# Forward pass of an attention, convolution and MLP layer stack

A Trainium2 kernel in Tile, and a series of changes to it. Each change is traced through the code, then its result is given.

The activations stay in SBUF as eight [128, 576] tiles, 512 prompt and 64 sample tokens, and each layer works on them in two halves of 256 and 320 columns. Every large product is split into high and low F32R parts, and `mm3` accumulates three matmuls per 128-row chunk in a one-bank PSUM tile of tag `mm`. The evacuations of the input projections multiply by the normalisation factor on the Vector engine, while the Scalar engine applies the table functions and makes the high parts. Generators yield parts, each a list of `Product` objects and an evacuation, which `finish` or a fixed step list consumes. Tile places the semaphores and the slots, and inside `manual_schedule` the named engines run in the order of the code.

## The inputs

The reference program's inputs, by name, type and shape:

~~~text
x_prompt: float32 [1, 512, 1024]
x_sample: float32 [1, 64, 1024]
cache_attn_k: float32 [2, 1, 128, 4, 64]
cache_attn_v: float32 [2, 1, 128, 4, 64]
state_conv: float32 [1, 1, 30, 1024]
state_ffn_conv: float32 [4, 1, 2, 5632]
rel_bias_table: float32 [32, 16]
norm_gain: float32 [4, 4, 1024]
attn_w_qkv: float32 [2, 1024, 1536]
attn_b_qkv: float32 [2, 1536]
attn_w_o: float32 [2, 1024, 1024]
attn_b_o: float32 [2, 1024]
attn_sinks: float32 [2, 16]
conv_w_pw1: float32 [1, 1024, 2048]
conv_b_pw1: float32 [1, 2048]
conv_w_dw: float32 [1, 31, 1024]
conv_b_dw: float32 [1, 1024]
conv_ln_g: float32 [1, 1024]
conv_ln_b: float32 [1, 1024]
conv_w_pw2: float32 [1, 1024, 1024]
conv_b_pw2: float32 [1, 1024]
cmlp_w_in: float32 [1, 1024, 4096]
cmlp_b_in: float32 [1, 4096]
cmlp_ln_g: float32 [1, 2048]
cmlp_ln_b: float32 [1, 2048]
cmlp_w_s: float32 [1, 4, 128, 128]
cmlp_b_s: float32 [1, 4, 128]
cmlp_w_out: float32 [1, 2048, 1024]
cmlp_b_out: float32 [1, 1024]
ffn_w_up: float32 [4, 1024, 5632]
ffn_w_dw: float32 [4, 3, 5632]
ffn_b_dw: float32 [4, 5632]
ffn_w_down: float32 [4, 2816, 1024]
~~~

## The kernel

This version passes the check below. Parts that the changes do not touch are left out, as marked.

~~~python
from contextlib import ExitStack
import concourse.bass as bass
import concourse.tile as tile
from concourse import mybir
from concourse.masks import make_identity
from concourse._compat import with_exitstack
F32 = mybir.dt.float32
F32R = mybir.dt.float32r
I32 = mybir.dt.int32
AF = mybir.ActivationFunctionType
ALU = mybir.AluOpType
AX = mybir.AxisListType
PSUM = bass.MemoryType.PSUM
DRAM = bass.MemoryType.DRAM
P = 128
D = 1024
KD = 8
NT = 576
HALF = ((0, 256), (256, 320))
FF = 2816
NF = 22
NEG = -1.0e30
APART = 1
CPACKS = (4, 4, 4, 4, 4, 4, 4, 4)
CORDER = (
# ... lines 26 to 34 left out
AORDER = (
# ... lines 36 to 56 left out
BORDER = {
# ... lines 58 to 100 left out
FTAIL = 8
MLAG = 2
LTAIL = 3
LNLAG = 2
OUTER = 3
SP1 = 2
EV = 3
OPART = 3
FLAG = 2
POOLW = 2
WCUT = 512
LT = 384
BUCKETS = {
# ... lines 114 to 131 left out
):
    nc = tc.nc
    V, S, G, T = nc.vector, nc.scalar, nc.gpsimd, nc.tensor
    def pool(name, bufs=1, **kw):
        return ctx.enter_context(tc.tile_pool(name=name, bufs=bufs, **kw))
# ... lines 137 to 149 left out
    def mm_tile(name):
        return mmp.tile([P, 512], F32, tag="mm", name=name)
    def ms_tile(name):
        return msp.tile([P, 512], F32, tag="ms", name=name)
    def h_tile(name, dt=F32R):
        return hp.tile([P, NT], dt, tag="h", name=name)
    def b_tile(name, shape, dt=F32):
        return bp.tile(shape, dt, tag="b", name=name)
    def u_tile(name, shape, dt=F32):
        return up.tile(shape, dt, tag="ub", name=name)
    def w_tile(name, shape, dt=F32):
        return wp.tile(shape, dt, tag="t", name=name)
    def dram(ap, off, dims):
        return bass.AP(ap.tensor, ap.offset + off, dims)
    ident = cp.tile([P, P], F32, tag="ident", name="ident")
    make_identity(nc, ident)
    ident4 = cp.tile([P, 32], F32, tag="ident4", name="ident4")
# ... lines 167 to 169 left out
    ones = cp.tile([P, P], F32, tag="ones", name="ones")
    G.memset(ones, 1.0)
    thirty2 = cp.tile([P, 1], F32, tag="thirty2", name="thirty2")
    G.memset(thirty2, 1.0 / 32)
    def columns(name, pieces, n, tile_pool=None, tag="ct", bufs=2):
        pt = ms_tile(f"{name}_ps")
        ct = (tile_pool or sp).tile([P, n], F32, tag=tag, bufs=bufs, name=name)
        at, group, used, stage = 0, [], 0, None
        cuts = []
        for src, rows in pieces:
            done = 0
            while done < rows:
                take = min(rows - done, P - used)
                cuts.append((src, done, take, at, used))
                done += take
                used += take
                if used == P:
                    at, used = at + P, 0
        starts = sorted({c[3] for c in cuts})
        for a in starts:
            stage = w_tile(f"{name}_r{a}", [P, P])
            m = 0
            for src, done, take, at_, used_ in cuts:
                if at_ == a:
                    to = stage[used_ : used_ + take]
                    if len(src.shape) == 3:
                        to = to.rearrange("r (a b) -> r a b", a=src.shape[1])
                    nc.sync.dma_start(to, src[done : done + take])
                    m = max(m, used_ + take)
            T.transpose(pt[:, a : a + m], stage[:m], ident[:m, :m])
        S.copy(ct, pt[:, :n])
        return ct
    def gain(i, s, t):
        c = (i * 4 + s) * 8 + t
        return gains[0][:, c : c + 1]
    def weights(name, load, shape, eng=V):
# ... lines 206 to 208 left out
        st = stp.tile([P, 1024], F32, tag="st", name=f"{name}_f")
        names = " ".join("abc"[: len(shape)])
        sizes = dict(zip("abc", shape))
        view = (lambda t: t[:, :n].rearrange(f"p ({names}) -> p {names}", **sizes))
        load(view(st))
        hi = whp.tile([P, 1024], F32R, tag="wh", name=f"{name}_h")
        lo = wlp.tile([P, 1024], F32R, tag="wl", name=f"{name}_l")
        for a in range(0, n, WCUT):
            e = min(n, a + WCUT)
            S.copy(hi[:, a:e], st[:, a:e])
            def low(eng=eng or V, a=a, e=e):
                eng.tensor_tensor(lo[:, a:e], st[:, a:e], hi[:, a:e].bitcast(F32), ALU.subtract)
# ... lines 221 to 226 left out
    def lo_eng(n):
        return V if n >= POOLW else None
    def rows_cols(w, k0, nk, c0, ncol):
        return w[k0 * P : (k0 + nk) * P, c0 : c0 + ncol].rearrange("(k p) c -> p k c", p=P)
    def wload(name, w, k0, nk, c0, ncol, eng=V):
        def load(st):
            nc.sync.dma_start(st, rows_cols(w, k0, nk, c0, ncol))
        return weights(name, load, [nk, ncol], eng)
    def mm3(ps, items, start=0, stop=None):
        n = len(items)
        for i in range(start, n if stop is None else stop):
            (lh, ll), (rh, rl) = items[i]
            T.matmul(ps, lh, rh, start=(i == 0), stop=False)
            T.matmul(ps, lh, rl, start=False, stop=False)
            T.matmul(ps, ll, rh, start=False, stop=(i == n - 1))
    def bank(name, m=P, n=512):
        made = []
        def get():
            if not made:
                made.append(mm_tile(name)[:m, :n])
            return made[0]
        return get
    class Product:
        def __init__(self, bank, items, w=0):
            self.bank, self.items, self.w = bank, items, w
        def all(self):
            mm3(self.bank(), self.items)
        def early(self, k):
            l, r = self.items[k]
            T.matmul(self.bank(), l[0], r[0], start=(k == 0), stop=False)
            T.matmul(self.bank(), l[self.w], r[1 - self.w], start=False, stop=False)
        def late(self):
            for k, (l, r) in enumerate(self.items):
                T.matmul(self.bank(), l[1 - self.w], r[self.w], start=False, stop=(k == len(self.items) - 1))
        def step(self, k):
            mm3(self.bank(), self.items, k, k + 1)
    def finish(parts):
        for part in parts:
            if part:
                for product in part[0]:
                    product.all()
                part[1]()
    def rsqrt_steps(name, ps, n, scale, eps):
        def narrow(tag, dt=F32):
            return sp.tile([P, 5], dt, tag=f"rq_{tag}", name=f"{name}_{tag}")[:, :n]
        v, b = narrow("v"), narrow("b", I32)
        y = b.bitcast(F32)
        t, u, z, w, o, s1, s2 = (narrow(tag) for tag in ("t", "u", "z", "w", "o", "s1", "s2"))
        return o, [
            lambda: V.tensor_scalar(v, ps, scale, eps, ALU.mult, ALU.add),
            lambda: V.tensor_scalar(b, v.bitcast(I32), -0.5, 1597463007.0, ALU.mult, ALU.add),
            lambda: V.tensor_tensor(t, y, y, ALU.mult),
            lambda: V.scalar_tensor_tensor(u, t, -0.5 * 0.375, v, ALU.mult, ALU.mult),
            lambda: V.scalar_tensor_tensor(z, u, 1.5 * 0.375, y, ALU.add, ALU.mult),
            lambda: V.tensor_tensor(s1, z, z, ALU.mult),
            lambda: V.scalar_tensor_tensor(s2, s1, 1.0 / 0.375**2, v, ALU.mult, ALU.mult),
            lambda: V.scalar_tensor_tensor(w, s2, 10.0 / 3.0, s2, ALU.subtract, ALU.mult),
            lambda: V.scalar_tensor_tensor(o, w, 5.0, z, ALU.add, ALU.mult),
        ]
    def rsqrt(*args):
        o, steps = rsqrt_steps(*args)
        for step in steps:
            step()
        return o
    class RowSums:
        def __init__(self, name, hf, ps=None):
            self.ps, self.hf, self.first = ms_tile(f"{name}_c") if ps is None else ps, hf, True
        def add(self, parts, last, weight=None):
            columns = [(0, P, 0, 0), (0, P, 1, P)] + [(0, 64, 2, 256), (64, 64, 2, 192)] * self.hf
            ops = [(t, c) for t in parts for c in columns]
            for q, (t, (o, m, j, a)) in enumerate(ops):
                T.matmul(self.ps[o : o + m, j : j + 1], t[:, a : a + m], (ones if weight is None else weight)[:, :1], start=self.first, stop=(last and q >= len(ops) - 1 - self.hf))
                self.first = False
        def all(self, parts):
            self.add(parts, True)
            return self.ps[:, : 2 + self.hf]
    def spread(name, r, hf, ps=None, upper=False):
        ps = ms_tile(f"{name}_b") if ps is None else ps
        for j in range(2):
            T.matmul(ps[:, j * P : (j + 1) * P], r[:, j : j + 1].to_broadcast([P, P]), ident, start=True, stop=True)
        if hf == 1:
            a = 64 * upper
            T.matmul(ps[:, 256:320], r[a : a + 64, 2:3].to_broadcast([64, P]), ident[a : a + 64, a : a + 64], start=True, stop=True)
        return ps[:, : HALF[hf][1]]
    def half(t, hf):
        a, n = HALF[hf]
        return t[:, a : a + n]
    class Squares:
        def __init__(self, name, acc, hf, apart, new=w_tile):
            self.name, self.acc, self.hf, self.apart, self.new = name, half(acc, hf), hf, apart, new
            self.n, self.parts, self.rows = 0, [self.acc], None
        def add(self, src, eng=None):
            def square(q):
                if eng:
# ... lines 321 to 333 left out
        def begin(self):
            self.rows = RowSums(self.name, self.hf)
            self.rows.add(self.parts[:-1], False)
            self.parts = self.parts[-1:]
        def sums(self):
            self.rows = self.rows or RowSums(self.name, self.hf)
            return self.rows.all(self.parts)
        @property
        def ps(self):
            return self.rows.ps
    class BankSums:
        def __init__(self, name, acc, hf, new, tag=ms_tile):
            self.name, self.acc, self.hf, self.new, self.tag = name, half(acc, hf), hf, new, tag
            self.n, self.parts, self.ps = 0, [], None
        def add(self, src):
            q = self.new(f"{self.name}_sq{self.n + len(self.parts)}", [P, 320])[:, : HALF[self.hf][1]]
            S.activation(q, src, AF.Square)
            self.parts.append(q)
        def flush(self):
# ... lines 353 to 358 left out
            self.parts = []
        def copy(self):
            S.copy(self.acc, self.ps[:, : HALF[self.hf][1]])
        def sums(self):
            rows = RowSums(self.name, self.hf, self.ps)
            rows.add([self.acc], True, thirty2)
            return self.ps[:, : 2 + self.hf]
    x = [xp.tile([P, NT], F32, tag=f"x{t}", name=f"x{t}") for t in range(KD)]
    class Norm:
        def __init__(self, i, s):
# ... lines 369 to 373 left out
            self.acc = cp.tile([P, NT], F32, tag="accx", name=f"{n}_acc")
            self.R = cp.tile([P, NT], F32, tag="R", name=f"{n}_R")
            self.r, self.sq = [None, None], [None, None]
        def high(self, t, hf):
            S.activation(half(self.hi[t], hf), half(x[t], hf), AF.Copy, scale=gain(self.i, self.s, t))
        def low(self, t, hf):
            V.scalar_tensor_tensor(half(self.lo[t], hf), half(x[t], hf), gain(self.i, self.s, t), half(self.hi[t], hf).bitcast(F32), ALU.mult, ALU.subtract)
# ... lines 381 to 387 left out
        def rms_steps(self, hf):
            self.r[hf], steps = rsqrt_steps(f"{self.name}_{hf}", self.sq[hf].sums(), 2 + hf, 1.0 / D, 1e-6)
            return steps
        keep = False
        def spread(self, hf):
            S.copy(half(self.R, hf), spread(f"{self.name}_{hf}", self.r[hf], hf, self.sq[hf].ps))
        def stats(self, hf):
            for step in self.rms_steps(hf):
                step()
            self.spread(hf)
        def pair(self, k, hf):
            return half(self.hi[k], hf), half(self.lo[k], hf)
        def products(self, w, hf):
            return [((w[0][:, k], w[1][:, k]), self.pair(k, hf)) for k in range(KD)]
        def tokens(self, k, a, n):
            return self.hi[k][:, a : a + n], self.lo[k][:, a : a + n]
    class Output:
        def __init__(self, i, s, bias=None):
# ... lines 406 to 408 left out
            acc = cp.tile([P, NT], F32, tag="accy", name=f"{self.name}_acc")
# ... lines 410 to 412 left out
        def psum(self, m, hf):
            return mm_tile(f"{self.name}_p{m}_{hf}")[:, : HALF[hf][1]]
        def evacuate(self, m, hf, ps, first, last, square=True):
            ys = half(self.y[m], hf)
            if not first:
                V.tensor_tensor(ys, ps, ys, ALU.add)
            elif self.bias is not None:
                S.activation(ys, ps, AF.Identity, bias=self.bias[:, m : m + 1])
            else:
                S.copy(ys, ps)
            if last and square:
                self.sq[hf].add(ys)
                if self.final:
                    S.activation(ys, ys, AF.Copy, scale=gain(self.i, self.s, m))
        def scale_steps(self, hf):
            self.r[hf], steps = rsqrt_steps(f"{self.name}_{hf}", self.sq[hf].sums(), 2 + hf, 1.0 / D, 1e-6)
            return steps
        def block(self, name, wchunk, per, kt, first, last, tail=4, m0=0):
            for m0 in range(m0, KD, per):
                wh, wl = wchunk(m0)
                nk = wh.shape[1]
                def items(m, hf):
                    c = (m - m0) * P
                    return [((wh[:, k, c : c + P], wl[:, k, c : c + P]), kt(k, hf)) for k in range(nk)]
                for hf in range(2):
                    for m in range(m0, m0 + per):
                        if hf and last and m0 >= KD - tail:
                            self.left.append((m, items(m, hf)))
                            continue
                        ps = self.psum(m, hf)
                        mm3(ps, items(m, hf))
                        self.evacuate(m, hf, ps, first, last)
            self.first = first
        def late(self):
            def run(m, items):
                ps = self.psum(m, 1)
                mm3(ps, items)
                return lambda **kw: self.evacuate(m, 1, ps, self.first, True, **kw)
            return [lambda u=u: run(*u) for u in self.left]
    CONV_ENGINES = {mybir.EngineType.Activation, mybir.EngineType.DVE, mybir.EngineType.Pool, mybir.EngineType.PE}
    def run_all(steps):
        while steps:
            steps.pop(0)()
    ENGINES = {mybir.EngineType.DVE, mybir.EngineType.PE}
    def between(out, n, begun):
        kind = "f" if out.s == 3 else "v" if out.i % 3 == 1 else "x"
        kind += "f" if n.s == 2 else "avm"[n.i % 3]
        late, evacuations = out.late(), {}
        lows, parts, chains, rb = {}, [[], []], {}, {}
        at = {}
        def part(hf, j):
            made = parts[hf]
            while sum(len(p[0]) for p in made) <= j:
                made.append(next(begun[len(made)]))
            return [q for p in made for q in p[0]][j]
        def times(*key):
            k = at[key] = at.get(key, -1) + 1
            return k
        def load(i):
            n0 = len(pending)
            next(begun[i // 2])
            lows[i] = pending[n0:]
            del pending[n0:]
# ... lines 476 to 535 left out
    def after(out):
        xo = {}
        def turned(name, src, b, c):
            n = 128 if b < 4 else 64
            pt = mm_tile(name)
            for t in range(4):
                T.transpose(pt[:n, t * P : (t + 1) * P], src[c * 4 + t][:, b * P : b * P + n], ident)
            return pt[:n]
        def turn(b, c):
            xo[b, c] = b_tile(f"xo{b}_{c}", [P, 512])[: 128 if b < 4 else 64]
            S.copy(xo[b, c], turned(f"xo{b}_{c}_p", x, b, c))
# ... lines 547 to 584 left out
    def fetch_x():
        pieces = {}
        for b in range(5):
            n = 128 if b < 4 else 64
            src = x_prompt[0, b * P : (b + 1) * P] if b < 4 else x_sample[0]
            for c in range(2):
                pieces[b, c] = b_tile(f"xin{b}{c}", [P, 512])
        def start(blocks):
            for b in blocks:
                n = 128 if b < 4 else 64
                src = x_prompt[0, b * P : (b + 1) * P] if b < 4 else x_sample[0]
                for c in range(2):
                    nc.sync.dma_start(pieces[b, c][:n], src[:, c * 512 : (c + 1) * 512])
        return pieces, start
    def turn_x(pieces, blocks):
        for b in blocks:
            n = 128 if b < 4 else 64
            for c in range(2):
                pt = mm_tile(f"xt{b}_{c}")
                for t in range(4):
                    T.transpose(pt[:, t * P : t * P + n], pieces[b, c][:n, t * P : (t + 1) * P], ident[:n, :n])
                for t in range(4):
                    (V.tensor_copy if t % 2 else S.copy)(x[c * 4 + t][:, b * P : b * P + n], pt[:, t * P : t * P + n])
    FBLK = ((0, 2), (2, 4), (6, 4), (10, 4), (14, 4), (18, 4))
    def ffn(i):
        wd = ffn_w_dw[i].rearrange("w (c p) -> (w c) p", p=P)
        bd = ffn_b_dw[i].rearrange("(c p) -> c p", p=P)
        st = state_ffn_conv[i, 0].rearrange("w (c p) -> (w c) p", p=P)
        ct = columns(f"f{i}_ct", [(wd, 132), (bd, 44), (st, 88)], 264).rearrange("p (s c) -> p s c", c=44)
        fo = sp.tile([P, 2, 2, 44], F32, tag="fo", bufs=1, name=f"f{i}_fo")
        yield
        a_hi, a_lo = {}, {}
        w_up, w_down = ffn_w_up[i], ffn_w_down[i]
        def pair(p):
            n = f"f{i}_{p}"
            ws = []
            for q in range(2):
                ws.append(wload(f"{n}_w{q}", w_up, 0, KD, q * FF + p * P, P, lo_eng(p)))
                yield
            ub = []
            def begin():
                for q in range(2):
                    c = q * NF + p
                    ub.append(up.tile([P, 580], F32, tag="ub", name=f"{n}_ub{q}"))
                    G.memset(ub[q][:, 0:2], 0.0)
                    G.tensor_copy(ub[q][:, 514:516], ct[:, 4:6, c])
            for hf in range(2):
                ps = [bank(f"{n}_p{hf}{q}", n=HALF[hf][1]) for q in range(2)]
                def evacuate(hf=hf, ps=ps):
                    if hf == 0:
                        begin()
                    for q in range(2):
                        b = 2 + hf * 256
                        V.tensor_tensor(ub[q][:, b : b + 256], ps[q]()[:, :256], h.R[:, hf * 256 : hf * 256 + 256], ALU.mult)
                        if hf == 1:
                            V.tensor_tensor(ub[q][:, 516:580], ps[q]()[:, 256:320], h.R[:, 512:576], ALU.mult)
                yield [Product(ps[q], h.products(ws[q], hf)) for q in range(2)], evacuate
            cv = [None, None]
            for q in range(2):
                c = q * NF + p
                G.tensor_copy(fo[:, 0, :, c], ub[q][:, 512:514])
                G.tensor_copy(fo[:, 1, :, c], ub[q][:, 578:580])
                y = w_tile(f"{n}_c{q}", [P, 578])
                S.activation(y, ub[q][:, 2:580], AF.Identity, bias=ct[:, 3, c : c + 1], scale=ct[:, 2, c : c + 1])
                V.scalar_tensor_tensor(y, ub[q][:, 1:579], ct[:, 1, c : c + 1], y, ALU.mult, ALU.add)
                V.scalar_tensor_tensor(y, ub[q][:, 0:578], ct[:, 0, c : c + 1], y, ALU.mult, ALU.add)
                cv[q] = y
            S.activation(cv[0], cv[0], AF.Gelu_apprx_tanh)
            am = w_tile(f"{n}_a", [P, NT])
            V.tensor_tensor(am[:, 0:512], cv[0][:, 0:512], cv[1][:, 0:512], ALU.mult)
            V.tensor_tensor(am[:, 512:576], cv[0][:, 514:578], cv[1][:, 514:578], ALU.mult)
            a_hi[p] = b_tile(f"{n}_ah", [P, NT], F32R)
            a_lo[p] = b_tile(f"{n}_al", [P, NT], F32R)
            S.copy(a_hi[p], am)
            V.tensor_tensor(a_lo[p], am, a_hi[p].bitcast(F32), ALU.subtract)
        def block(b):
            k0, nk = FBLK[b]
            last = b == len(FBLK) - 1
            def wchunk(m0):
                return wload(f"f{i}_d{b}_{m0}", w_down, k0, nk, m0 * P, 256)
            def kt(k, hf):
                return half(a_hi[k0 + k], hf), half(a_lo[k0 + k], hf)
            out.block(f"f{i}_b{b}", wchunk, 2, kt, b == 0, last, tail=FTAIL)
        h = Norm(i, 2)
        begun = [pair(p) for p in range(2)]
        yield h, begun
        out = Output(i, 3)
        b = 0
        for p in range(NF):
            finish(begun[p] if p < 2 else pair(p))
            if b < len(FBLK) - 2 and p == sum(FBLK[b]) - 1 + FLAG:
                block(b)
                b += 1
        while b < len(FBLK):
            if b == len(FBLK) - 1:
                yield
            block(b)
            b += 1
        yield out
        for s, dst in ((0, p_ffn_conv), (1, s_ffn_conv)):
            pt = ms_tile(f"f{i}_fo{s}")
            T.transpose(pt[:88, :P], fo[:, s].rearrange("p t c -> p (t c)"), ident)
            rows = sp.tile([88, P], F32, tag="forow", bufs=1, name=f"f{i}_fr{s}")
            S.copy(rows, pt[:88, :P])
            nc.sync.dma_start(dst[i, 0].rearrange("w (c p) -> (w c) p", p=P), rows)
    rel = []
    def relative_bias():
        if rel:
            return rel[0]
        table = cp.tile([32, 16], F32, tag="table", name="table")
        nc.sync.dma_start(table, rel_bias_table)
        oh = b_tile("onehot_sb", [32, LT])
        nc.sync.dma_start(oh, onehot)
        pb = ms_tile("bias_ps")
        T.matmul(pb[:16, :LT], table, oh, start=True, stop=True)
        bsb = b_tile("bias_sb", [16, LT])
        S.mul(bsb, pb[:16, :LT], 8.0)
        bias_1 = dp.tile([16, LT], F32, tag="bias1", name="bias_1")
        nc.sync.dma_start(bias_1, bsb)
        bias_r = dp.tile([P, 16 * LT], F32, tag="biasr", name="bias_r")
        nc.sync.dma_start(bias_r, bass.AP(bias_1.tensor, bias_1.offset, [[0, P], [1, 16 * LT]]))
        rel.append(bias_r)
        return bias_r
    def attention(i, j, late=False):
# ... lines 709 to 713 left out
        ct = sp.tile([P, 18], F32, tag="ct", name=f"{n}_ct")
        vb = sp.tile([P, 256], F32, tag="mix", name=f"{n}_vb")
        sink = sp.tile([P, 2, 16], F32, tag="sink", name=f"{n}_sink")
        nsink = sp.tile([P, 2, 16], F32, tag="nsink", name=f"{n}_nsink")
        vt = [b_tile(f"{n}_v{c}", [P, 2, 256]) for c in range(3)]
        ks = b_tile(f"{n}_ks", [P, 2, 192])
        def constants():
            rows = w_tile(f"{n}_rows", [18, P])
            for p in range(2):
                nc.sync.dma_start(rows[p * 4 : p * 4 + 4].rearrange("g (s d) -> g s d", s=2), qb[p])
# ... lines 724 to 747 left out
        def project(name, w, hf, bias, prompt, sample):
            ps = bank(name, n=HALF[hf][1])
            def evacuate():
                for dst, a, e in ((prompt, 0, 256), (sample, 256, 320))[: 1 + hf]:
                    V.tensor_tensor(dst, ps()[:, a:e], h.R[:, hf * 256 + a : hf * 256 + e], ALU.mult)
                    S.activation(dst, dst, AF.Identity, bias=bias)
            return Product(ps, h.products(w, hf)), evacuate
        kt = [b_tile(f"{n}_k{p}", [P, 512]) for p in range(2)]
        def key(p, hf):
            return project(f"{n}_kp{p}{hf}", wk[p], hf, ct[:, 8 + p : 9 + p], kt[p][:, hf * 256 : hf * 256 + 256], ks[:, p, 128:192])
        vtok = lambda b: vt[b // 2][:, b % 2] if b < 4 else vt[2][:64, 0]
        def value(b):
            m = 128 if b < 4 else 64
            ps = bank(f"{n}_vp{b}", m, 256)
            def evacuate():
                r = h.r[b // 2] if b < 4 else h.r[1]
                c = b % 2 if b < 4 else 2
                V.scalar_tensor_tensor(vtok(b), ps(), r[:m, c : c + 1], vb[:m], ALU.mult, ALU.add)
            return Product(ps, [(h.tokens(k, b * P, m), (wv[k // 4][0][:, k % 4], wv[k // 4][1][:, k % 4])) for k in range(KD)], 1), evacuate
        def together(parts):
            products, evacuations = zip(*parts)
            return products, lambda: [e() for e in evacuations]
# ... lines 770 to 801 left out
        def split(key, *args):
            n0 = len(pending)
            ws[key] = weights(*args, None)
            lows[key] = pending[n0:]
            del pending[n0:]
        def query_weights(p, g):
            def load(st):
                for s in range(2):
                    c = p * 512 + s * 256 + g * 64
                    nc.sync.dma_start(st[:, :, s * 64 : s * 64 + 64], rows_cols(w_qkv, 0, KD, c, 64))
# ... lines 812 to 820 left out
        def parts_of(p, g, hf):
            return ((qt[p, g][:, hf * 256 : hf * 256 + 256], 0, 256), (qs[:, p, g], 256, 320))[: 1 + hf]
# ... lines 823 to 854 left out
        class Unit:
# ... lines 856 to 864 left out
            def next(self, kind):
                k = self.at.get(kind, 0)
                self.at[kind] = k + 1
                return k
            def sc(self, j):
                return self.st[j // 2][:, j % 2, : self.nk]
            def narrow(self, tag):
                return sp.tile([P, 4], F32, tag=tag, bufs=3, name=f"{self.name}_{tag}")[:, : self.nh]
            def by_s(self, t):
                return t if self.smp else t.rearrange("p (s c) -> p s c", s=2)
            def of_sink(self, t):
                if self.smp:
                    return t[:, 1, 0:8].rearrange("p (a s c) -> p a s c", a=2, s=2)[:, self.p, :, self.c]
                return t[:, 0].rearrange("p (a s g) -> p a s g", a=2, s=2)[:, self.p, :, 2 * self.c : 2 * self.c + 2]
# ... lines 879 to 895 left out
            def maxima(self):
                j, ps, bias = self.left.pop(0)
                V.tensor_tensor_reduce(out=self.sc(j), in0=ps, in1=bias, scale=0.125, scalar=NEG, op0=ALU.add, op1=ALU.max, accum_out=self.mx[:, j : j + 1])
            def shift(self):
                self.nm, self.es = self.narrow("nm"), self.narrow("es")
                V.scalar_tensor_tensor(self.by_s(self.nm), self.by_s(self.mx), -1.0, self.of_sink(nsink), ALU.mult, ALU.min)
                V.tensor_tensor(self.by_s(self.es), self.of_sink(sink), self.by_s(self.nm), ALU.add)
# ... lines 903 to 907 left out
            def exp_sink(self):
                S.activation(self.es, self.es, AF.Exp)
            def reciprocals(self):
                self.ri = self.narrow("ri")
                V.tensor_tensor(self.es, self.es, self.den, ALU.add)
                V.reciprocal(self.ri, self.es)
            def scale_vector(self):
                j = 2 * self.next("a")
                V.tensor_scalar(self.sc(j), self.sc(j), self.ri[:, j : j + 1], None, ALU.mult)
            def scale_gpsimd(self):
                j = 2 * self.next("g") + 1
                G.tensor_tensor(self.sc(j), self.sc(j), self.ri[:, j : j + 1].to_broadcast([P, self.nk]), ALU.mult)
            def turn(self):
                k, nh = self.next("T"), self.nh
                if k == 0:
# ... lines 923 to 928 left out
            def keep(self):
                k, nh = self.next("P"), self.nh
                pp, kn = self.turned[k]
                pT = up.tile([P, 512], F32, tag="ub", name=f"{self.name}_pt{k}")
# ... lines 933 to 945 left out
            def columns(self, kind):
                q = self.next(kind)
                w = 64 if self.smp else P
                return (self.p, 2 * self.c + q), self.po[:, q * w : (q + 1) * w], slice(self.b * P, self.b * P + w)
# ... lines 950 to 954 left out
            def low(self):
                o, src, at = self.columns("w")
                V.tensor_tensor(o_lo[o][:, at], src, o_hi[o][:, at].bitcast(F32), ALU.subtract)
# ... lines 958 to 965 left out
        def output_tile(p):
            return lambda k, hf: (half(o_hi[p, k], hf), half(o_lo[p, k], hf))
# ... lines 968 to 975 left out
        def output_sum(m):
            hf = summed.get(m, 0)
            summed[m] = hf + 1
            V.tensor_scalar(half(out.y[m], hf), first_half[m][hf], out.bias[:, m : m + 1], None, ALU.add)
        units = {}
        def unit(u):
            if u not in units:
                units[u] = Unit(u)
            return units[u]
        def do(kind, at):
# ... lines 986 to 1001 left out
            else:
                t = unit(at)
                {
                    "S": t.scores, "m": t.maxima, "n": t.shift, "e": t.exp, "f": t.exp_sink, "r": t.reciprocals, "a": t.scale_vector,
                    "g": t.scale_gpsimd, "T": t.turn, "P": t.keep, "V": t.values, "o": t.high, "w": t.low,
                }[kind]()
        with tc.manual_schedule(engines=CONV_ENGINES):
            for step in AORDER.split():
                kind, at, count = step[0], int(step[1:3]), int(step[3:] or 1)
                for _ in range(count):
                    do(kind, at)
        yield
        def wchunk(m0):
            return weights(*output_load(1, m0))
        out.block(f"{n}_o", wchunk, 2, output_tile(1), False, True, tail=8)
        yield out
    NB = 606
    def conv_module(i, j):
        n = f"v{i}"
        rows = lambda a, k: (a[j].rearrange("(c p) -> c p", p=P), k)
        packs, at = [], 296
        four = {}
        for c, np_ in enumerate(CPACKS):
            four[c] = at
            for q in range(4):
                at += np_
                packs.append((dram(conv_w_dw[j], c * P + q * 32, [[4 * D, np_], [D, 4], [1, 32]]), np_))
        ct = columns(f"{n}_ct", [rows(conv_b_pw1, 16), rows(conv_b_dw, 8), rows(conv_ln_g, 8), rows(conv_ln_b, 8), rows(conv_b_pw2, 8), (conv_w_dw[j].rearrange("w (c p) -> (w c) p", p=P), 248), *packs], at)
        wt = ct[:, 48:296].rearrange("p (w c) -> p w c", c=8)
        stt = columns(f"{n}_st", [(state_conv[j, 0].rearrange("w (c p) -> (w c) p", p=P), 240)], 240, tag="mix").rearrange("p (w c) -> p w c", c=8)
        gl, po = {}, []
        halves, place = {}, {}
        ngain = sp.tile([P, 8], F32, tag="ngain", bufs=1, name=f"{n}_ngain")
        V.tensor_scalar(ngain, ct[:, 24:32], -1.0, None, ALU.mult)
        ds = {}
        yield
        def weights_in(c, q, eng):
            return wload(f"{n}_{c}_w{q}", conv_w_pw1[j], 0, KD, q * D + c * P, P, eng)
        def begin_gated(c):
            g = gl[c] = b_tile(f"{n}_{c}_glu", [P, 636])
            G.memset(g[:, 0:30], 0.0)
            G.tensor_copy(g[:, 542:572], stt[:, :, c])
        class Gated:
            def __init__(self, c, hf, ws):
                self.c, self.hf, self.m = c, hf, f"{n}_{c}"
                self.ps = [bank(f"{self.m}_p{hf}{q}", n=HALF[hf][1]) for q in range(2)]
                self.products = [Product(self.ps[q], h.products(ws[q], hf)) for q in range(2)]
            def turn(self):
                self.t = []
                for q in range(2):
                    self.t.append(up.tile([P, 320], F32, tag="ub", name=f"{self.m}_t{self.hf}{q}")[:, : HALF[self.hf][1]])
                    V.tensor_tensor(self.t[q], self.ps[q](), half(h.R, self.hf), ALU.mult)
            def sigmoid(self):
                S.activation(self.t[1], self.t[1], AF.Sigmoid, bias=ct[:, 8 + self.c : 9 + self.c])
            def gate(self):
                c, g = self.c, gl[self.c]
                for to, a, e in ((30, 0, 256), (572, 256, 320))[: 1 + self.hf]:
                    to += 256 * self.hf * (a == 0)
                    V.scalar_tensor_tensor(g[:, to : to + e - a], self.t[0][:, a:e], ct[:, c : c + 1], self.t[1][:, a:e], ALU.add, ALU.mult)
            def all(self):
                self.turn()
                self.sigmoid()
                self.gate()
        def pointwise(c):
            ws = []
            for q in range(2):
                ws.append(weights_in(c, q, lo_eng(c)))
                yield
            begin_gated(c)
            for hf in range(2):
                half_ = Gated(c, hf, ws)
                if hf:
                    halves[c] = [None, half_]
                    place.update({(kind, c): 1 for kind in "tig"})
                yield half_.products, half_.all
        cuts = ((0, 256), (256, NB))
        class Tile:
            def __init__(self, c):
                self.c = c
                self.m = f"{n}_{c}"
                self.packs = CPACKS[c]
                self.te = 4 * self.packs
                self.k = {"e": 0, "d": self.te}
            @property
            def g(self):
                return gl[self.c]
            def copies(self):
                w = NB + self.te - 4
                self.cp = [b_tile(f"{self.m}_g{q}", [P, w]) for q in range(4)]
                for q in range(4):
                    for s in range(4):
                        nc.sync.dma_start(self.cp[q][32 * s : 32 * s + 32], self.g[32 * q : 32 * q + 32, s : s + w])
            def diagonals(self):
                self.dg = []
                for q in range(2):
                    o, np_ = four[self.c] + 2 * q * self.packs, 2 * self.packs
                    t = h_tile(f"{self.m}_dg{q}", F32)[:, : np_ * 32].rearrange("p (n m) -> p n m", m=32)
                    V.tensor_tensor(t, ident4[:, None, :].to_broadcast([P, np_, 32]), ct[:, o : o + np_, None].to_broadcast([P, np_, 32]), ALU.mult)
                    self.dg += [t[:, : self.packs], t[:, self.packs :]]
            def tap(self, kind):
                k = self.k[kind]
                self.k[kind] += 1
                return k, wt[:, k, self.c : self.c + 1], self.g[:, k : k + NB]
            def vector(self):
                k, w, g = self.tap("d")
                if k == self.te:
                    self.cv = b_tile(f"{self.m}_cv", [P, NB])
                    S.activation(self.cv, g, AF.Identity, bias=ct[:, 16 + self.c : 17 + self.c], scale=w)
                else:
                    V.scalar_tensor_tensor(self.cv, g, w, self.cv, ALU.mult, ALU.add)
            def tensor(self):
                k = self.k["e"]
                self.k["e"] += 1
                if k == 0:
                    self.pc = [mm_tile(f"{self.m}_pc{z}") for z in range(2)]
                for z, (a, e) in enumerate(cuts):
                    for q in range(4):
                        T.matmul(
                            self.pc[z][32 * q : 32 * q + 32, : e - a], self.dg[q][:, k], self.cp[q][:, a + 4 * k : e + 4 * k],
                            start=(k == 0), stop=(self.c < 4 and k == self.packs - 1),
                        )
            def tensor_end(self):
                pc = self.pc
                T.matmul(pc[0][:, :256], ident, about[:, :256], start=False, stop=True)
                T.matmul(pc[1][:, :256], ident, about[:, 256:512], start=False, stop=False)
                T.matmul(pc[1][:, 286:350], ident, about[:, 512:], start=False, stop=True)
            def join(self):
                d = b_tile(f"{self.m}_d", [P, NT])
# ... lines 1130 to 1133 left out
            def state(self):
                c, g = self.c, self.g
                if c % 2 == 0:
                    po.append(sp.tile([30, 2, 256], F32, tag="mix", name=f"{n}_po{c}"))
# ... lines 1138 to 1140 left out
            def rows(self):
                c, pt = self.c, self.pt
                S.copy(po[c // 2][:, :, (c % 2) * P : (c % 2 + 1) * P], pt[:30, : 2 * P].rearrange("p (a b) -> p a b", a=2))
                if c % 2:
                    for s, dst in ((0, p_conv), (1, s_conv)):
                        nc.sync.dma_start(dst[j, 0][:, (c // 2) * 256 : (c // 2 + 1) * 256], po[c // 2][:, s])
            def square(self):
                self.sq = u_tile(f"{self.m}_sq", [P, NT])
                S.activation(self.sq, ds[self.c], AF.Square)
# ... lines 1150 to 1182 left out
        def tile_of(c):
            if c not in tiles:
                tiles[c] = Tile(c)
            return tiles[c]
# ... lines 1187 to 1191 left out
        def do(kind, c):
            if kind == "K":
                S.activation(sp.tile([P, 1], F32, tag="mu", name=f"{n}_silu"), ones[:, :1], AF.Silu)
# ... lines 1195 to 1241 left out
        def wchunk(m0):
            if m0 in out_ws:
                return out_ws[m0][0]
            return wload(f"{n}_w2{m0}", conv_w_pw2[j], 0, KD, m0 * P, P)
        def kt(k, hf):
            return half(c_hi[k], hf), half(c_lo[k], hf)
        with tc.manual_schedule(engines={*ENGINES, mybir.EngineType.Activation}):
            rb, db, chains, dr = {}, {}, [], {}
            for hf in range(2):
# ... lines 1251 to 1257 left out
                dm, d2, vr, dr[hf] = (sp.tile([P, 3], F32, tag=tag, name=f"{n}_{tag}{hf}")[:, :nb] for tag in ("dm", "d2", "vr", "dr"))
# ... lines 1259 to 1287 left out
            def low():
                t, c, hf = work.pop(0)
                V.tensor_tensor(half(c_lo[c], hf), t, half(c_hi[c], hf).bitcast(F32), ALU.subtract)
            def products(ms, hf, k):
                for m in ms:
                    if k == 0:
                        po[m, hf] = out.psum(m, hf)
                    wh, wl = wchunk(m)
                    mm3(po[m, hf], [((wh[:, q], wl[:, q]), kt(q, hf)) for q in range(KD)], k, k + 1)
            def evacuate(ms, hf):
                for m in ms:
                    out.evacuate(m, hf, po[m, hf], True, True)
# ... lines 1300 to 1325 left out
    def chunk_mlp(i, j):
# ... lines 1327 to 1329 left out
        wsT = sp.tile([P, 4, P], F32, tag="mix", name=f"{n}_wsT")
# ... lines 1331 to 1337 left out
        bsb = sp.tile([P, 4, P], F32, tag="mix", name=f"{n}_bsb")
        nc.sync.dma_start(bsb, dram(cmlp_b_s[j], 0, [[0, P], [128, 4], [1, 128]]))
        wsum = sp.tile([P, 4, P], F32, tag="mix2", bufs=1, name=f"{n}_wsum")
# ... lines 1341 to 1345 left out
        stats = sp.tile([P, 5, 4, 6], F32, tag="bn", bufs=1, name=f"{n}_bn")
# ... lines 1347 to 1349 left out
        def v_cols(c):
# ... lines 1351 to 1356 left out
            for hf, blocks in enumerate(((0, 1), (2, 3, 4))):
                ps, products = {}, []
                for b in blocks:
                    m = 128 if b < 4 else 64
                    ps[b] = bank(f"{n}_vp{c}{b}", m, 256)
                    products.append(Product(ps[b], [(h.tokens(k, b * P, m), (wv[k // 4][0][:, k % 4], wv[k // 4][1][:, k % 4])) for k in range(KD)], 1))
                def evacuate(hf=hf, blocks=blocks, ps=ps):
                    for b in blocks:
                        m = 128 if b < 4 else 64
                        rc = b % 2 if b < 4 else 2
                        vs = v[b, c // 2][:m, (c % 2) * 256 : (c % 2 + 1) * 256]
                        V.scalar_tensor_tensor(vs, ps[b](), h.r[hf][:m, rc : rc + 1], bias[:m], ALU.mult, ALU.add)
                        S.activation(vs, vs, AF.Gelu_apprx_tanh)
                        if c % 2:
                            V.bn_stats(stats[:m, b, c // 2], v[b, c // 2][:m])
# ... lines 1372 to 1377 left out
        mv = sp.tile([P, 5, 2], F32, tag="mv", bufs=1, name=f"{n}_mv")
# ... lines 1379 to 1383 left out
        nm = sp.tile([P, 5], F32, tag="nm5", bufs=1, name=f"{n}_nm")
# ... lines 1385 to 1403 left out
        def u_tile(c):
            m = f"{n}_u{c}"
            w = wload(f"{m}_w", w_in, 0, KD, c * P, P)
            us[c] = u = up.tile([P, NT], F32, tag="ub", name=m)
# ... lines 1408 to 1412 left out
        def gate_tile(c):
            m, g, u = f"{n}_u{c}", c // 4, us[c]
            gate = up.tile([P, NT], F32, tag="ub", name=f"{m}_g")
            shift = sp.tile([P, P], F32, tag="shift", name=f"{m}_t")
# ... lines 1417 to 1436 left out
        MBLK = ((0, 2), (2, 2), (4, 2), (6, 2), (8, 4), (12, 4))
        def block(b):
            k0, nk = MBLK[b]
            last = b == len(MBLK) - 1
            per = 8 // nk
            def wchunk(m0):
                return wload(f"{n}_wo{b}{m0}", w_out, k0, nk, m0 * P, per * P)
            def kt(k, hf):
                return half(a_hi[k0 + k], hf), half(a_lo[k0 + k], hf)
            out.block(f"{n}_o{b}", wchunk, per, kt, b == 0, last, tail=8)
# ... lines 1447 to 1460 left out
        yield out
    def first(h, begun, constants):
        pieces, fetch = fetch_x()
        fetch((0,))
# ... lines 1465 to 1509 left out
_INS = [
# ... lines 1511 to 1516 left out
_OUTS = [
# ... lines 1518 to 1527 left out
def kernel(**inputs):
# ... lines 1529 to 1533 left out
    for name in _INS:
        a = np.ascontiguousarray(inputs[name])
        arrays[f"in_{name}_dram"] = a
        args.append(nc.dram_tensor(f"in_{name}_dram", a.shape, mybir.dt.from_np(a.dtype), kind="ExternalInput").ap())
    a = _onehot()
    arrays["onehot_dram"] = a
    args.append(nc.dram_tensor("onehot_dram", a.shape, F32, kind="ExternalInput").ap())
    for i, shape in enumerate(_OUTS):
        args.append(nc.dram_tensor(f"out_{i}_dram", shape, F32, kind="ExternalOutput").ap())
# ... lines 1543 to 1547 left out
~~~

## The check

Each version is built for the chip and then run in the instruction-level simulator with its race detector on. The run must end, and the outputs must be finite and agree with the reference within bounds. A version can fail by a data race (a PSUM bank conflict among them), a semaphore race, a deadlock, NaN or inf, wrong values, a read of memory that it has not written, or a refusal by the build. The simulator fills memory that was never written with NaN and refuses most reads of bytes that still belong to an earlier tile. Tile gives a tile its slot at its first write; tiles of one tag take their slots in the order in which the code first writes them, while other ready work may be reordered; a deadlock over slots is found when the kernel is built.

## Change 1, to the kernel above

~~~diff
--- before.py
+++ after.py
@@ -1028,6 +1028,12 @@
                 packs.append((dram(conv_w_dw[j], c * P + q * 32, [[4 * D, np_], [D, 4], [1, 32]]), np_))
         ct = columns(f"{n}_ct", [rows(conv_b_pw1, 16), rows(conv_b_dw, 8), rows(conv_ln_g, 8), rows(conv_ln_b, 8), rows(conv_b_pw2, 8), (conv_w_dw[j].rearrange("w (c p) -> (w c) p", p=P), 248), *packs], at)
         wt = ct[:, 48:296].rearrange("p (w c) -> p w c", c=8)
+        pm = w_tile(f"{n}_pm", [P, P])
+        V.tensor_copy(pm.rearrange("p (r s) -> p r s", s=4), ident.rearrange("p (s r) -> p r s", s=4))
+        pps = ms_tile(f"{n}_tp_ps")
+        T.matmul(pps[:, : at - 296], pm, ct[:, 296:at], start=True, stop=True)
+        tp = sp.tile([P, at - 296], F32, tag="tp", bufs=1, name=f"{n}_tp")
+        S.copy(tp, pps[:, : at - 296])
         stt = columns(f"{n}_st", [(state_conv[j, 0].rearrange("w (c p) -> (w c) p", p=P), 240)], 240, tag="mix").rearrange("p (w c) -> p w c", c=8)
         gl, po = {}, []
         halves, place = {}, {}
@@ -1089,8 +1095,8 @@
                 w = NB + self.te - 4
                 self.cp = [b_tile(f"{self.m}_g{q}", [P, w]) for q in range(4)]
                 for q in range(4):
-                    for s in range(4):
-                        nc.sync.dma_start(self.cp[q][32 * s : 32 * s + 32], self.g[32 * q : 32 * q + 32, s : s + w])
+                    src = self.g[32 * q : 32 * q + 32, 0:w]
+                    nc.sync.dma_start(self.cp[q], bass.AP(src.tensor, src.offset, [src.ap[0], [1, 4], [1, w]]))
             def diagonals(self):
                 self.dg = []
                 for q in range(2):
~~~

The four shifted copies that `copies` makes for each `q` become one DMA with a hand-built source pattern, and `conv_module` also builds a row-permuted copy of the packed taps, `tp`. Two things are to be checked: whether the partition order this DMA gives `self.cp` is the order in which `diagonals` lays out `self.dg`, and whether the hand-built pattern reads only written columns of `self.g`.

The new DMA walks its source as 32 partitions, then `[1, 4]`, then `[1, w]`, into 128 rows of `w`. Row 4r + s of `self.cp[q]` therefore receives channel r at shift s. `diagonals` still takes its weights from `ct[:, o : o + np_, None]`. Those columns are packed with `[[4 * D, np_], [D, 4], [1, 32]]` and transposed in `columns`, so partition 32s + r holds the tap of shift s for channel r. The two orders meet where 4r + s = 32s + r, which is partitions 0 and 127 only. `tp` does hold the taps in the order 4r + s, but no line reads it.

`w` is 606 + 16 - 4 = 618, so the last column read is 3 + 617 = 620. `begin_gated` writes columns 0:30 and 542:572, and `gate` writes 30:286, 286:542 and 572:636. Every column read is written, and the later steps stay inside a partition.

In `tensor`, `self.dg[q][:, k]` thus weights 126 of the 128 rows with the tap of another channel or shift, and `self.pc` accumulates a wrong convolution.

Verdict: it gives wrong values.

Result: the version gave wrong values.

~~~text
output 0 (1, 512, 1024): relative error 5.829e-01 (under 2e-2 is asked for); farthest at (0, 431, 313): 4.819441318511963 for -4.049677848815918
output 1 (1, 64, 1024): relative error 5.847e-01 (under 2e-2 is asked for); farthest at (0, 63, 358): -3.969069242477417 for 3.6058831214904785
output 2 (2, 1, 128, 4, 64): relative error 4.209e-01 (under 2e-2 is asked for); farthest at (1, 0, 15, 3, 31): 2.5662124156951904 for 0.06509369611740112
output 3 (2, 1, 128, 4, 64): relative error 4.241e-01 (under 2e-2 is asked for); farthest at (1, 0, 109, 1, 21): -1.203841209411621 for 1.2668514251708984
output 4 (1, 1, 30, 1024): relative error 2.403e-06 (under 2e-2 is asked for); farthest at (0, 0, 0, 926): 0.15751443803310394 for 0.1575075089931488
[cut]
~~~

## Change 2, to the kernel above

This one passes the check and is taken as given; a later change starts from it.

~~~diff
--- before.py
+++ after.py
@@ -239,6 +239,18 @@
             T.matmul(ps, lh, rh, start=(i == 0), stop=False)
             T.matmul(ps, lh, rl, start=False, stop=False)
             T.matmul(ps, ll, rh, start=False, stop=(i == n - 1))
+    def mm3_both(ps, items):
+        units = [[u for (lh, ll), (rh, rl) in its for u in ((lh, rh), (lh, rl), (ll, rh))] for its in items]
+        n = len(units[0]) - 1
+        for turn in range(2):
+            for u in range(n):
+                for q in range(2):
+                    at = q ^ turn
+                    l, r = units[at][u]
+                    T.matmul(ps[at], l[64 * q : 64 * q + 64], r[64 * q : 64 * q + 64], start=(not turn and u == 0), stop=(turn == 1 and u == n - 1))
+            if not turn:
+                for at in range(2):
+                    T.matmul(ps[at], *units[at][n], start=False, stop=False)
     def bank(name, m=P, n=512):
         made = []
         def get():
~~~

## Change 3, on top of change 2

~~~diff
--- before.py
+++ after.py
@@ -272,11 +272,15 @@
                 T.matmul(self.bank(), l[1 - self.w], r[self.w], start=False, stop=(k == len(self.items) - 1))
         def step(self, k):
             mm3(self.bank(), self.items, k, k + 1)
-    def finish(parts):
+    def finish(parts, both=False):
         for part in parts:
             if part:
-                for product in part[0]:
-                    product.all()
+                ps = part[0]
+                if both and len(ps) == 2:
+                    mm3_both([p.bank() for p in ps], [p.items for p in ps])
+                else:
+                    for product in ps:
+                        product.all()
                 part[1]()
     def rsqrt_steps(name, ps, n, scale, eps):
         def narrow(tag, dt=F32):
@@ -682,11 +686,12 @@
         yield h, begun
         out = Output(i, 3)
         b = 0
-        for p in range(NF):
-            finish(begun[p] if p < 2 else pair(p))
-            if b < len(FBLK) - 2 and p == sum(FBLK[b]) - 1 + FLAG:
-                block(b)
-                b += 1
+        with tc.manual_schedule(engines={mybir.EngineType.PE}):
+            for p in range(NF):
+                finish(begun[p] if p < 2 else pair(p), True)
+                if b < len(FBLK) - 2 and p == sum(FBLK[b]) - 1 + FLAG:
+                    block(b)
+                    b += 1
         while b < len(FBLK):
             if b == len(FBLK) - 1:
                 yield
~~~

In `ffn`, `finish` now runs paired products through `mm3_both`, and the loop over `p` is placed under `manual_schedule` for the PE. Two things are to be checked: whether the code's PE order lets every tile the matmuls wait for be written and released, and whether `mm3_both` gives each bank its complete sum without two row halves writing one bank at the same time.

In the loop a part's matmuls read `ws[q]` and `h`, which earlier code writes. `block(b)` reads `a_hi` and `a_lo` of pairs that ended at least `FLAG` = 2 pairs before: blocks 0 to 3 come at p = 3, 7, 11 and 15. A part opens two `mm` tiles, as two `product.all()` calls did, and `part[1]()` reads both next. Each matmul waits only for earlier code, so the fixed PE order closes no circle.

With `KD` = 8 a product has 24 units, and `n` is 23. Turn 0 sends rows 0-63 to `ps[0]` and rows 64-127 to `ps[1]`, unit 23 follows at full height, and turn 1 swaps the halves. Each bank gets 23 × 2 + 1 matmuls, one `start` and one `stop`, so the sum is complete.

Turn 0 ends with rows 64-127 into `ps[1]`, and turn 1 begins with rows 0-63 into `ps[1]`, on the same 128 partitions. Between them stand two more PE matmuls and no completion wait. The Trainium skill's PSUM page leaves ordering different row tiles on one bank to software, so these writes race.

Verdict: it fails with a data race.

Result: the version failed with a data race.

~~~text
PsumBankConflict: PSUM bank conflict (core 0): PE WRITE(f0_2_p01_3452) and the earlier PE WRITE(f0_2_p01_3452) both use PSUM bank 5, partitions 0-31, and nothing orders them: the earlier instruction is PE instruction #1605 and engine PE is only synchronized with PE instructions through #1544. PSUM collision: two Tensor Engine matmuls from different row tiles (stationary operands at SBUF partitions 64 and 0, tiling mode 64x128) write the same PSUM bank quadrant (partitions 0-127 and 0-127) without ordering. The PE array runs different row tiles of one tiling mode concurrently; on trn2 this is NRT error 1004 (PSUM_COLLISION) at 4 or more fp32 columns per matmul and silently wrong sums at 1-2 columns. Order the two with a semaphore wait, or put them on different banks. (neuron-cc's scheduler fences such pairs, in a pass concourse does not run; Tile serializes the accesses to each PSUM bank.)
[cut]
~~~

## Change 4, to the kernel above

This one passes the check and is taken as given; later changes start from it.

~~~diff
--- before.py
+++ after.py
@@ -239,6 +239,14 @@
             T.matmul(ps, lh, rh, start=(i == 0), stop=False)
             T.matmul(ps, lh, rl, start=False, stop=False)
             T.matmul(ps, ll, rh, start=False, stop=(i == n - 1))
+    def mm3_halves(ps, items):
+        units = [[u for (lh, ll), (rh, rl) in its for u in ((lh, rh), (lh, rl), (ll, rh))] for its in items]
+        n = len(units[0])
+        for u in range(n):
+            for at in range(len(ps)):
+                l, r = units[at][u]
+                for q in range(2):
+                    T.matmul(ps[at][q](), l[64 * q : 64 * q + 64], r[64 * q : 64 * q + 64], start=(u == 0), stop=(u == n - 1))
     def bank(name, m=P, n=512):
         made = []
         def get():
@@ -266,6 +274,11 @@
                 for product in part[0]:
                     product.all()
                 part[1]()
+    def finish_halves(parts):
+        for part in parts:
+            if part:
+                mm3_halves(part[2], [p.items for p in part[0]])
+                part[1](part[2])
     def rsqrt_steps(name, ps, n, scale, eps):
         def narrow(tag, dt=F32):
             return sp.tile([P, 5], dt, tag=f"rq_{tag}", name=f"{name}_{tag}")[:, :n]
~~~

## Change 5, on top of change 4

~~~diff
--- before.py
+++ after.py
@@ -643,7 +643,8 @@
                     G.tensor_copy(ub[q][:, 514:516], ct[:, 4:6, c])
             for hf in range(2):
                 ps = [bank(f"{n}_p{hf}{q}", n=HALF[hf][1]) for q in range(2)]
-                def evacuate(hf=hf, ps=ps):
+                two = [[ps[q], bank(f"{n}_r{hf}{q}", n=HALF[hf][1])] for q in range(2)]
+                def evacuate(two=None, hf=hf, ps=ps):
                     if hf == 0:
                         begin()
                     for q in range(2):
@@ -651,7 +652,7 @@
                         V.tensor_tensor(ub[q][:, b : b + 256], ps[q]()[:, :256], h.R[:, hf * 256 : hf * 256 + 256], ALU.mult)
                         if hf == 1:
                             V.tensor_tensor(ub[q][:, 516:580], ps[q]()[:, 256:320], h.R[:, 512:576], ALU.mult)
-                yield [Product(ps[q], h.products(ws[q], hf)) for q in range(2)], evacuate
+                yield [Product(ps[q], h.products(ws[q], hf)) for q in range(2)], evacuate, two
             cv = [None, None]
             for q in range(2):
                 c = q * NF + p
@@ -684,7 +685,10 @@
         out = Output(i, 3)
         b = 0
         for p in range(NF):
-            finish(begun[p] if p < 2 else pair(p))
+            if p < 2:
+                finish(begun[p])
+            else:
+                finish_halves(pair(p))
             if b < len(FBLK) - 2 and p == sum(FBLK[b]) - 1 + FLAG:
                 block(b)
                 b += 1
~~~

In `ffn`, each part now carries a third element, `two`, with two banks per product, and pairs from the third on run through `finish_halves`, one bank per 64-row half. Two things are to be checked: whether `mmp` has slots for the four `mm` tiles that a part holds open at once, and whether `evacuate` puts the sum of both banks of each product into `ub`.

In `mm3_halves` unit 0 first writes `ps[0]`, its `_r` bank, `ps[1]` and its `_r` bank, and all four stay open until unit 23. Each `mm` tile is 512 fp32 values, one 2 KiB bank, so a part holds four of the eight PSUM banks. The `bufs` of `mmp` is not printed, and the fault below does not depend on it. The halves of one product never share a bank: rows 0-63 go to `two[q][0]`, rows 64-127 to `two[q][1]`.

`part[1](part[2])` binds the banks to the first parameter, `two`, while `hf` and `ps` keep their defaults. The only banks that the body of `evacuate` reads are `ps[q]()`, in `ps[q]()[:, :256]` and `ps[q]()[:, 256:320]`, and `ps[q]` is `two[q][0]`. No line of the body uses `two`, and no line of the kernel reads an `_r` bank.

For p = 2 to 21, 20 of the 22 pairs, `ub` thus receives the sum over 64 of every 128 rows, 512 of the 1024 input channels. The other half of each product is lost, and `fo`, the gated activation and the down projection are computed from this `ub`.

Verdict: it gives wrong values.

Result: the version gave wrong values.

~~~text
output 0 (1, 512, 1024): relative error 8.191e-01 (under 2e-2 is asked for); farthest at (0, 114, 426): 6.857329845428467 for -5.579953670501709
output 1 (1, 64, 1024): relative error 7.973e-01 (under 2e-2 is asked for); farthest at (0, 63, 218): 1.8140509128570557 for -8.97669792175293
output 2 (2, 1, 128, 4, 64): relative error 5.595e-01 (under 2e-2 is asked for); farthest at (1, 0, 51, 0, 24): 3.1584668159484863 for -0.1964145451784134
output 3 (2, 1, 128, 4, 64): relative error 5.641e-01 (under 2e-2 is asked for); farthest at (1, 0, 123, 2, 12): 3.0744855403900146 for -0.11076153814792633
output 4 (1, 1, 30, 1024): relative error 5.878e-01 (under 2e-2 is asked for); farthest at (0, 0, 3, 671): -0.6710352897644043 for 1.1646946668624878
[cut]
~~~
